# A change to a kernel

A Trainium2 kernel in raw Bass. Each change is traced through the code before it is run; then its result is given, and at the end why.

## The inputs

From the reference program:

~~~python
D_MODEL = 1024
BATCH = 1
SEQ = 256
DEPTH = 2
N_MIXERS = 2
D_FF = 2816
HG_HEADS = 8
HG_KEY = D_MODEL // HG_HEADS
HG_VAL = D_MODEL // HG_HEADS
HG_CHUNK = 64
FOX_HEADS = 16
FOX_HEAD_DIM = D_MODEL // FOX_HEADS
Q_BLOCK = 128
N_HG_LAYERS = (DEPTH + 1) // 2
N_FOX_LAYERS = DEPTH // 2
EPS = 1e-6
MASK_VALUE = -1e30
MIN_GATE = 1e-30
DEPTH_2 = 1
CHUNK = 64
SB_HEADS = 8
SB_HEAD_DIM = 64
SB_WIDTH = SB_HEADS * SB_HEAD_DIM
DA_HEADS = 4
DA_HEAD_DIM = 64
DA_V_DIM = 2 * DA_HEAD_DIM
DA_QK_WIDTH = DA_HEADS * 2 * DA_HEAD_DIM
DA_V_WIDTH = DA_HEADS * DA_V_DIM
N_SUB = 3
NEG = -1e30
IN_SIZES = (SB_WIDTH, SB_WIDTH, SB_WIDTH, DA_QK_WIDTH, DA_QK_WIDTH, DA_V_WIDTH, D_MODEL, D_MODEL)
IN_WIDTH = sum(IN_SIZES)
IN_SPLITS = tuple(int(v) for v in np.cumsum(IN_SIZES)[:-1])
_drawn_inputs = setup_inputs
def setup_inputs(seed=0):
    out = dict(first_inputs(seed))
    for name, value in second_inputs(seed + 1).items():
        if name != "x":
            out[name + "_2"] = value
    return out
def setup_inputs(seed=0):
    import zlib
    import numpy as np
    out = dict(_drawn_inputs(seed))
    spreads = {}
    factors = {'fox_q_norm_g': 7.245,
     'fox_k_norm_g': 8.0,
     'b_ada_2': 4.715,
     'da_lambda_q1_2': 40.574,
     'da_lambda_k1_2': 64.0,
     'da_lambda_q2_2': 2.96,
     'da_subln_2': 12.908}
    for name, (base, spread) in spreads.items():
        noise = np.random.default_rng([zlib.crc32(name.encode()), seed]).standard_normal(out[name].shape)
        drawn = base * np.exp(spread * noise) if base else spread * noise
        out[name] = __import__('jax').numpy.asarray(drawn.astype(out[name].dtype))
    for name, factor in factors.items():
        out[name] = (out[name] * factor).astype(out[name].dtype)
    return out
~~~

## The kernel

This version passes the check below. Parts that the changes do not touch are left out, as marked.

~~~python
import math
from contextlib import ExitStack
import numpy as np
import concourse.bass as bass
import concourse.mybir as mybir
from concourse.alu_op_type import AluOpType as ALU
F32 = mybir.dt.float32
F32R = mybir.dt.float32r
U8 = mybir.dt.uint8
ACT = mybir.ActivationFunctionType
AX_X = mybir.AxisListType.X
P = 128
T = 256
TILES = T // P
D = 1024
KD = D // P
F = 2816
FC = 256
NF = F // FC
COLS = 512
HALF = D // COLS
SLOT = 4 * COLS
SLOTS = 4
EPS = 1e-6
HG_H = 8
FOX_H, FOX_D = 16, 64
SB_H, SB_D = 8, 64
DA_H, DA_D, DA_V = 4, 64, 128
CHUNK = 64
LAMBDA_INIT = 0.8 - 0.6 * math.exp(-0.3 * 0)
# ... lines 31 to 34 left out
RESID = (0.5, 1.0, 0.5)
ADA_W = 3 * D
ADA_U = 128
ADA_N = ADA_W // ADA_U
FOX_IN = 4 * D + FOX_H
TM_IN = 5120
UP_BANK, HT_BANK, SMALL_BANK = 4, 6, 7
CONSTS = ("ident", "ones", "cum", "neg_suffix", "neg_ones", "before", "before_add", "no_mask", "causal_add")
LEVELS = (0, 64, 32, 16, 8, 4, 2, 1)
def shape_tables():
    i, j = np.arange(P)[:, None], np.arange(P)[None, :]
    t = {
        "ident": (i == j) * 1.0, "ones": np.ones((P, P)), "cum": (i <= j) * 1.0,
# ... lines 48 to 52 left out
    levels = []
    for h in LEVELS:
        same = (i // (2 * h) == j // (2 * h)) & (i % (2 * h) < h) & (j % (2 * h) >= h) if h else i == j
        levels.append(same)
    levels = np.concatenate(levels, axis=1).astype(np.float32)
# ... lines 58 to 60 left out
        for first, n, at in ((0, P, 0), (P, T, P)):
# ... lines 62 to 65 left out
    def __init__(self, kind, chunks, filled, seen, name, turned=None, norm=None):
        self.kind, self.chunks, self.filled = kind, chunks, tuple(filled)
        self.ffn, self.kept = seen["ffn"], seen["kept"]
        self.result = seen["result"]
        self.name, self.turned, self.norm = name, turned, norm
def plan():
    filled, stages = [0] * SLOTS, []
    seen = {"ffn": 0, "kept": 0, "result": 0}
    def add(kind, chunks, **more):
# ... lines 75 to 102 left out
        self.engine, self.sem, self.n = engine, sem, 0
# ... lines 104 to 113 left out
def build(nc, a, out):
# ... lines 115 to 117 left out
    with ctx:
        def sb(name, shape, dtype=F32):
            return ctx.enter_context(nc.sbuf_tensor(name, shape, dtype))
        def sem(name):
            return ctx.enter_context(nc.semaphore(name))
# ... lines 123 to 126 left out
        w_hi = sb("w_hi", [P, SLOTS, SLOT], F32R)
        w_lo = sb("w_lo", [P, SLOTS, SLOT], F32R)
        gate = sb("gate", [P, TILES, FC])
        hidden = sb("hidden", [P, TILES, FC])
        hT_hi = sb("hT_hi", [P, 2, T], F32R)
# ... lines 132 to 138 stand in the diff
        mod_gate = sb("mod_gate", [P, 3, KD])
        c_silu = sb("c_silu", [P, KD])
        lb = sb("lb", [P, 6, HG_H])
        small = sb("small", [P, 512])
# ... lines 143 to 149 stand in the diff
        ident = C["ident"]
        ROWS_A = 116
# ... lines 152 to 157 left out
        n_ss, n_std, n_rstd = small[:, 0:4], small[:, 4:8], small[:, 8:12]
        eps_col = small[:, 12:13]
# ... lines 160 to 166 stand in the diff
                                        for i in range(4))
        d_ss, d_std, d_rstd = (small[:, 464 + 8 * i:472 + 8 * i] for i in range(3))
        def region(at, *shape):
            n = math.prod(shape)
            r = arena[:, at:at + n]
# ... lines 172 to 183 left out
        hg_p = region(0, TILES, 4 * D)
        hg_g0, hg_g1 = region(0, 2048), region(4096, 2048)
        hg_qT, hg_kT, hg_b = region(8192, 2048), region(10240, 2048), region(12288, 2048)
# ... lines 187 to 199 stand in the diff
        tm_r = [0, 1536, 5120, 6656]
# ... lines 201 to 204 left out
        split_used = [sem(f"split_used{s}") for s in range(SLOTS)]
        x_loaded = [sem("x_loaded0"), sem("x_loaded1")]
        ident_loaded, rows_loaded, consts_loaded = sem("ident_loaded"), sem("rows_loaded"), sem("consts_loaded")
        levels_loaded = sem("levels_loaded")
        small_loaded = sem("small_loaded")
        cols_turned, cols_ready = sem("cols_turned"), sem("cols_ready")
        c_ready, eps_ready, lb_exp = sem("c_ready"), sem("eps_ready"), sem("lb_exp")
        lam_sum, lam_exp, lam_one, lam_wide, lam_ready = (sem(n) for n in (
            "lam_sum", "lam_exp", "lam_one", "lam_wide", "lam_ready"))
        zf_loaded, zf_rounded, zf_split = sem("zf_loaded"), sem("zf_rounded"), sem("zf_split")
        lb_diff, levels_ready = sem("lb_diff"), sem("levels_ready")
# ... lines 216 to 219 left out
        actT_hi_ready, actT_ready = sem("actT_hi_ready"), sem("actT_ready")
# ... lines 221 to 227 stand in the diff
        gates0_done = sem("gates0_done")
# ... lines 229 to 236 left out
            "hg_f", "hg_ln", "hg_kT_ready", "hg_b_ready", "hg_zeroed"))
# ... lines 238 to 245 stand in the diff
            "fx_scored", "fx_max", "fx_exp", "fx_pT", "fx_pT_act", "fx_pT_dve", "fx_pv", "fx_gate", "fx_o"))
# ... lines 247 to 269 left out
        def acc(half, t):
            return ps[:, HALF * t + half, :]
# ... lines 272 to 274 left out
        def result_done(engine, st, t):
            if t == 0:
                engine.wait_ge(result0_done, st.result + 1)
            else:
                engine.wait_ge(split_used[3], st.filled[3] + (2 if st.kind == "ffn" else 1))
# ... lines 280 to 288 left out
        def _(sp):
# ... lines 290 to 292 left out
            def up_weights(st, c):
                w_gate, w_up, _ = ffn_w[st.ffn]
                for half, (s, n) in enumerate((first_slot(st, c), (1, st.filled[1] + c))):
# ... lines 296 to 299 left out
                    nc.sync.dma_start(to[:, :, FC:COLS], w_up[:, ks, bass.ds(c * FC, FC)]).then_inc(raw_loaded[s], 16)
            def down_weights(st, c, s, fills):
                free(s, st.filled[s] + fills)
                rows = ffn_w[st.ffn][2].rearrange("(c k p) n -> p c k n", p=P, k=2)[:, bass.ds(c, 1), :, :]
                to = raw[:, s:s + 1, :].rearrange("p c (k n) -> p c k n", k=2)
                for k in range(2):
                    nc.sync.dma_start(to[:, :, k, :], rows[:, :, k, :]).then_inc(raw_loaded[s], 16)
            def proj_pair(st, i):
                for s in range(SLOTS):
# ... lines 309 to 311 left out
                    for part in range(2):
                        ks = slice(k + 2 * part, k + 2 * part + 2)
                        nc.sync.dma_start(to[:, 2 * part:2 * part + 2, :],
                                          proj_w[st.name][:, ks, bass.ds(c * COLS, COLS)]).then_inc(raw_loaded[s], 16)
# ... lines 316 to 348 left out
        @block.gpsimd
# ... lines 350 to 357 stand in the diff
                    .then_inc(lo_ready[s], 1)
# ... lines 359 to 364 stand in the diff
            pool.wait_ge(hg_kT_ready, 1)
            for n, h in enumerate(LEVELS[1:] + (P,)):
# ... lines 367 to 375 left out
            def ada_unit(piece, i, s):
# ... lines 377 to 383 left out
                nc.gpsimd.tensor_tensor(r[:, 0:4, :], r[:, 0:4, :], r[:, 4:8, :], ALU.add).then_inc(ada_by4, 1)
                pool.wait_ge(ada_by4, n + 1)
                nc.gpsimd.tensor_tensor(r[:, 0:2, :], r[:, 0:2, :], r[:, 2:4, :], ALU.add).then_inc(ada_by2, 1)
# ... lines 387 to 409 left out
        def _(pe):
            def three(to, hi, lo, whi, wlo, start, stop):
                nc.tensor.matmul(to, hi, whi, start=start, stop=False, skip_group_check=True)
                nc.tensor.matmul(to, hi, wlo, start=False, stop=False, skip_group_check=True)
                return nc.tensor.matmul(to, lo, whi, start=False, stop=stop, skip_group_check=True)
# ... lines 415 to 425 left out
            def tile_product(st, to, b, t, between=None):
                tok = slice(t * P, (t + 1) * P)
                for k in range(KD):
# ... lines 429 to 436 left out
                    if k % 4 == 3 and t == TILES - 1:
                        last.then_inc(split_used[s], 1)
# ... lines 439 to 450 left out
            def ffn(st):
                filled, n = st.filled, st.ffn * NF
                def up(c, s):
                    if s == 0 and positive(2 * (n + c)):
                        pe.wait_ge(hidden_ready, 2 * (n + c))
                    slot, fills = (1, filled[1] + c) if s else first_slot(st, c)
                    pe.wait_ge(lo_ready[slot], fills + 1)
                    for t in range(TILES):
                        for kk in range(4):
                            k = 4 * s + kk
                            w = slice(kk * COLS, (kk + 1) * COLS)
                            tok = slice(t * P, (t + 1) * P)
                            last = three(ps[:, UP_BANK + t, :], actT_hi[:, k, tok], actT_lo[:, k, tok],
                                         w_hi[:, slot, w], w_lo[:, slot, w], k == 0, k == KD - 1)
# ... lines 465 to 490 stand in the diff
                first_chunk(st, [ps[:, UP_BANK + t, :] for t in range(TILES)], up0_done)
# ... lines 492 to 494 left out
                turn_hidden(0)
                up(1, 1)
                down(0, True)
                with pe.Fori(2, NF - 1) as c:
                    up(c, 0)
                    turn_hidden(c - 1)
                    up(c, 1)
                    down(c - 1, False)
                up(NF - 1, 0)
# ... lines 504 to 519 stand in the diff
                filled = st.filled
                def chunk(i, b):
# ... lines 522 to 524 left out
                    for s in (2 * b, 2 * b + 1):
                        pe.wait_ge(lo_ready[s], filled[s] + i + 1)
                        for t in range(TILES):
                            tok = slice(t * P, (t + 1) * P)
# ... lines 529 to 535 left out
                        last.then_inc(split_used[s], 1)
# ... lines 537 to 543 left out
            def gate_part(st, b, half, t, to):
                s, n = 2 * b + half, st.chunks // 2
                tok = slice(t * P, (t + 1) * P)
# ... lines 547 to 551 left out
                if t == TILES - 1:
                    last.then_inc(split_used[s], 1)
# ... lines 554 to 559 left out
            def out_proj(st, src):
                turn_tile(st, src, 0)
                tile_product(st, acc(0, 0), 0, 0, lambda: turn_tile(st, src, 1))
                tile_product(st, acc(1, 0), 1, 0).then_inc(result0_done, 1)
# ... lines 564 to 580 left out
                    last = nc.tensor.matmul(ps[:, HT_BANK + k // 4, (k % 4) * P:(k % 4 + 1) * P], C["ones"],
                                            gate_diag[:, k, :], start=True, stop=True)
                last.then_inc(gate_wide, 1)
            def hgrn(st):
# ... lines 585 to 626 left out
                pe.wait_ge(hg_masked, len(LEVELS) + 1)
# ... lines 628 to 635 left out
            def fox(st):
# ... lines 637 to 639 left out
                pe.wait_ge(small_loaded, 16 * 5)
                for t in range(TILES):
                    to = ps[:, SMALL_BANK, t * FOX_H:(t + 1) * FOX_H]
# ... lines 643 to 660 stand in the diff
                    for k in range(KD):
# ... lines 662 to 670 left out
                def score(g):
                    if g:
                        pe.wait_ge(fx_max, g)
# ... lines 674 to 686 stand in the diff
                    pe.wait_ge(fx_exp, 8 * (g + 1))
                    if g == 0:
# ... lines 689 to 718 left out
                for g in range(4):
                    turn_p(g)
                    if g + 2 < 4:
                        score(g + 2)
# ... lines 723 to 729 stand in the diff
                starts = (0, 512, 1536, 2048)
# ... lines 731 to 739 left out
                def sb_scores(j):
                    if j >= 2:
                        pe.wait_ge(sb_w, 2 * (j - 1))
                    for hh in range(2):
                        rows = slice(64 * hh, 64 * hh + 64)
# ... lines 745 to 772 left out
                def gates(n):
                    for _ in range(n):
                        b, half, t = parts.pop(0)
# ... lines 776 to 789 left out
                def da_scores(h):
# ... lines 791 to 793 left out
                    for sub in range(2):
                        rows = slice(64 * sub, 64 * sub + 64)
# ... lines 796 to 832 left out
            def branch(st):
                pe.wait_ge(yd_ready, 2)
                for s in range(SLOTS):
                    pe.wait_ge(lo_ready[s], st.filled[s] + 1)
                    for t in range(TILES):
                        tok = slice(t * P, (t + 1) * P)
# ... lines 839 to 867 left out
        def _(act):
            step = InOrder(act, act_step)
            def split_hi(s, n):
                act.wait_ge(raw_loaded[s], 32 * (n + 1))
                if positive(n):
                    act.wait_ge(split_used[s], n)
                nc.scalar.copy(w_hi[:, s, :], raw[:, s, :]).then_inc(hi_ready[s], 1)
            def turn(st, b):
                act.wait_ge(turned, 4 * st.turned + b + 1)
                src, ks, tok = turned_bank(b)
# ... lines 878 to 894 left out
            def norm(st, t):
# ... lines 896 to 902 left out
                nc.scalar.activation(n_std[:, t:t + 1], n_ss[:, t:t + 1], ACT.Sqrt, bias=eps_col, scale=1.0 / D).then_inc(stds, 1)
            def post(st, t):
                i = st.result - 6
                if i < 0:
                    return
                result_done(act, st, t)
                nc.scalar.activation(junk[:, t, :].rearrange("p (h n) -> p h n", h=HALF), ps[:, HALF * t:HALF * t + HALF, :],
                                     ACT.Square, accum_out=n_ss[:, 2 + t:3 + t]).then_inc(post_sq, 1)
                act.wait_ge(post_sq, 2 * i + t + 1)
                nc.scalar.activation(n_std[:, 2 + t:3 + t], n_ss[:, 2 + t:3 + t], ACT.Sqrt, bias=eps_col, scale=1.0 / D)\
                    .then_inc(post_std, 1)
            def load_sqrt():
                nc.scalar.activation(sqrt_col, eps_col, ACT.Sqrt).then_inc(sqrt_loaded, 1)
            def second_chunk(st):
# ... lines 917 to 927 stand in the diff
                    if b == 2:
# ... lines 929 to 941 left out
            def wide(st):
                if st.norm >= 6:
                    act.wait_ge(gate_wide, st.norm - 6 + 1)
                    act.wait_ge(ada_summed, ADA_N * 3)
                    nc.scalar.copy(gate_row.rearrange("p (h n) -> p h n", h=HALF), ps[:, HT_BANK:HT_BANK + 2, :])\
                        .then_inc(gate_row_ready, 1)
# ... lines 948 to 954 stand in the diff
                    nc.scalar.activation(gate[:, 0, :], ps[:, UP_BANK, 0:FC], ACT.Silu).then_inc(gate_ready, 1)
                    act.wait_ge(split_used[1], filled[1] + c + 1)
                    nc.scalar.activation(gate[:, 1, :], ps[:, UP_BANK + 1, 0:FC], ACT.Silu).then_inc(gate_ready, 1)
# ... lines 958 to 960 left out
                with act.Fori(1, NF - 1) as c:
                    split_hi(2, filled[2] + c - 1)
                    turned_hi(c - 1)
                    split_hi(0, filled[0] + c)
                    silu(c)
                    split_hi(1, filled[1] + c + 1)
                split_hi(2, filled[2] + NF - 2)
# ... lines 968 to 986 stand in the diff
                    for b in range(2):
                        for s in ((2, 3), (0, 1))[b]:
                            split_hi(s, filled[s] + i + b)
                        act.wait_ge(proj0_done, st.kept + 2 * i + b + 1)
                        nc.scalar.copy(keep[:, 0, bass.ds((2 * i + b) * COLS, COLS)], acc(b, 0)).then_inc(kept0, 1)
# ... lines 992 to 999 left out
            def gates(st, b, t, keep, func, bank, ready):
                if t == 0:
                    act.wait_ge(gates0_done, 2 * ("hg_in", "fox_in", "tm_in").index(st.name) + b + 1)
                else:
                    act.wait_ge(split_used[2 * b + 1], st.filled[2 * b + 1] + st.chunks // 2)
                at = (st.chunks - 2 + b) * COLS
                nc.scalar.activation(keep[:, t, at:at + COLS], bank(b, t), func).then_inc(ready, 1)
            def hgrn(st):
                for b in range(4):
                    act.wait_ge(hg_turned, b + 1)
                    nc.scalar.activation(hg_qT[:, b * COLS:(b + 1) * COLS], ps[:, b, :], ACT.Silu).then_inc(hg_q, 1)
# ... lines 1011 to 1022 left out
                for n in range(len(LEVELS)):
                    g = (hg_g0, hg_g1)[n % 2]
                    act.wait_ge(hg_diff, 2 * n + 2)
                    nc.scalar.activation(g, g, ACT.Exp).then_inc(hg_decay, 1)
# ... lines 1027 to 1039 left out
            def fox(st):
# ... lines 1041 to 1043 left out
                for t in range(TILES):
                    nc.scalar.activation(fx_sq[:, t, :], fx_p[:, t, 0:2 * D], ACT.Square).then_inc(fx_squared, 1)
                act.wait_ge(fx_z, 1)
# ... lines 1047 to 1052 stand in the diff
                    gates(st, b, t, fx_p, ACT.Sigmoid, acc, fx_gate)
                for b in range(4):
# ... lines 1055 to 1070 left out
                for g in range(4):
                    act.wait_ge(fx_pT, g + 1)
                    nc.scalar.copy(fx_s[g % 2][:, 0:COLS], ps[:, 3, :]).then_inc(fx_pT_act, 1)
# ... lines 1074 to 1078 left out
            def token_mixer(st):
# ... lines 1080 to 1093 left out
                def weights(j):
# ... lines 1095 to 1097 left out
                    nc.scalar.activation(diag, diag, ACT.Exp).then_inc(sb_w, 1)
                    nc.scalar.activation(w[:, :, P:T], ps[:, 2 * (j % 2):2 * (j % 2) + 2, P:T], ACT.Exp).then_inc(sb_w, 1)
# ... lines 1100 to 1126 left out
                for h in range(DA_H):
# ... lines 1128 to 1132 left out
                    nc.scalar.copy(region(tm_r[2 * (h % 2) + 1], P + T), ps[:, 6 + h % 2, 0:P + T]).then_inc(da_pT_ready, 1)
# ... lines 1134 to 1151 left out
            nc.scalar.dma_start(ident, a["consts"][:, 0:P]).then_inc(ident_loaded, 16)
# ... lines 1153 to 1160 left out
            for v in (a["fox_q_norm_g"], a["fox_k_norm_g"]):
                for i in range(2):
                    nc.scalar.dma_start(rows_a[at:at + 1, i * FOX_D:(i + 1) * FOX_D], v).then_inc(rows_loaded, 16)
# ... lines 1164 to 1172 stand in the diff
            act.wait_ge(eps_ready, 1)
            load_sqrt()
            after_out(None, stages[0])
            act.wait_ge(cols_ready, 1)
            nc.scalar.activation(c_silu[:, :], c_cols, ACT.Silu).then_inc(c_ready, 1)
# ... lines 1178 to 1184 stand in the diff
                nxt = following[id(st)]
                if st.kind == "ffn":
                    ffn(st)
# ... lines 1188 to 1208 left out
        def _(dve):
            step = InOrder(dve, dve_step)
            def split_lo(s, n):
                dve.wait_ge(hi_ready[s], n + 1)
                nc.vector.tensor_tensor(w_lo[:, s, :], raw[:, s, :], w_hi[:, s, :].bitcast(F32), ALU.subtract)\
                    .then_inc(lo_ready[s], 1)
            def turn(st, b):
                dve.wait_ge(actT_hi_ready, 4 * st.turned + b + 1)
                src, ks, tok = turned_bank(b)
                lo, hi = actT_lo[:, ks, tok], actT_hi[:, ks, tok].bitcast(F32)
# ... lines 1219 to 1263 left out
            def residual(st, t):
                if st.result < 6:
                    result_done(dve, st, t)
                    for half in range(HALF):
                        at = x[:, t, half * COLS:(half + 1) * COLS]
                        last = nc.vector.scalar_tensor_tensor(at, acc(half, t), 1.0 if st.kind == "out" else 0.5, at,
                                                              ALU.mult, ALU.add)
                        if half == 0:
                            step.mark(last)
                    step.wait()
                    last.then_inc(x_ready, 1)
                else:
                    dve.wait_ge(post_std, 2 * (st.result - 6) + t + 1)
                    step(nc.vector.reciprocal(n_rstd[:, 2 + t:3 + t], n_std[:, 2 + t:3 + t]))
                    for half in range(HALF):
                        at = slice(half * COLS, (half + 1) * COLS)
                        step.mark(nc.vector.scalar_tensor_tensor(xn[:, t, at], acc(half, t), n_rstd[:, 2 + t:3 + t],
                                                                 gate_row[:, at], ALU.mult, ALU.mult))
                    step.wait()
                    nc.vector.tensor_tensor(x[:, t, :], x[:, t, :], xn[:, t, :], ALU.add).then_inc(x_ready, 1)
            def second_chunk(st):
# ... lines 1285 to 1296 stand in the diff
                for b in range(1, 4):
# ... lines 1298 to 1313 left out
            def ffn(st):
                filled, n = st.filled, st.ffn * NF
                def turned_lo(c):
                    dve.wait_ge(hT_hi_ready, st.ffn * (NF - 1) + c + 1)
                    nc.vector.tensor_tensor(hT_lo[:, :, :], ps[:, HT_BANK, :].rearrange("p (f t) -> p f t", f=2),
                                            hT_hi[:, :, :].bitcast(F32), ALU.subtract).then_inc(hT_ready, 1)
                def product(c):
                    for t in range(TILES):
                        dve.wait_ge(gate_ready, 2 * (n + c) + t + 1)
                        nc.vector.tensor_tensor(hidden[:, t, :], gate[:, t, :], ps[:, UP_BANK + t, FC:COLS], ALU.mult)\
                            .then_inc(hidden_ready, 1)
# ... lines 1325 to 1327 left out
                with dve.Fori(1, NF - 1) as c:
                    split_lo(2, filled[2] + c - 1)
                    turned_lo(c - 1)
                    split_lo(0, filled[0] + c)
                    product(c)
                    split_lo(1, filled[1] + c + 1)
                split_lo(2, filled[2] + NF - 2)
# ... lines 1335 to 1349 stand in the diff
                    for b in range(2):
                        for s in ((2, 3), (0, 1))[b]:
                            split_lo(s, filled[s] + i + b)
                        dve.wait_ge(split_used[2 * b + 1], filled[2 * b + 1] + i + 1)
                        nc.vector.tensor_copy(keep[:, 1, bass.ds((2 * i + b) * COLS, COLS)], acc(b, 1)).then_inc(kept1, 1)
# ... lines 1355 to 1358 left out
            def hgrn(st):
                dve.wait_ge(consts_loaded, 16)
                dve.wait_ge(levels_ready, 1)
# ... lines 1362 to 1376 left out
                nc.vector.tensor_copy(small[:, 501:502], eps_col).then_inc(hg_kT_ready, 1)
# ... lines 1378 to 1381 left out
                    step.mark(nc.vector.tensor_tensor_scan(hg_b[:, at], C["ones"], hg_sc_flat[:, at], 0.0, ALU.mult, ALU.add))
                step.wait()
                nc.vector.tensor_copy(small[:, 502:503], eps_col).then_inc(hg_b_ready, 1)
                spans = LEVELS[1:] + (P,)
                def halves(r, h):
                    return r.rearrange("p (n two h) -> p n two h", two=2, h=h)
                def diffs(n):
# ... lines 1389 to 1396 left out
                    else:
                        nc.vector.tensor_tensor(g[:, :, 1, :], second, r, ALU.subtract).then_inc(hg_diff, 1)
                    nc.vector.tensor_tensor(g[:, :, 0, :], r, first, ALU.subtract).then_inc(hg_diff, 1)
# ... lines 1400 to 1403 left out
                def masked(n):
# ... lines 1405 to 1417 left out
                    nc.vector.tensor_copy(small[:, 503:504], eps_col).then_inc(hg_masked, 1)
# ... lines 1419 to 1430 left out
                for t in range(TILES):
                    dve.wait_ge(hg_sq, t + 1)
                    n = slice(t * HG_H, (t + 1) * HG_H)
                    nc.vector.tensor_reduce(h_ss[:, n], hg_g0[:, t * D:(t + 1) * D].rearrange("p (g n) -> p g n", n=P),
                                            AX_X, ALU.add).then_inc(hg_mean, 1)
# ... lines 1436 to 1450 left out
                split_lo(3, nxt.filled[3])
                for b in range(4):
                    turn(by_name["hg_out"], b)
            def fox(st):
# ... lines 1455 to 1467 stand in the diff
                    qk = fx_p[:, t, 0:2 * D].rearrange("p (g n) -> p g n", n=FOX_D)
                    nc.vector.tensor_tensor(qk, qk, f_rstd[:, 32 * t:32 * t + 32].unsqueeze(2).to_broadcast([P, 32, FOX_D]),
# ... lines 1470 to 1516 left out
                for t in range(TILES):
                    dve.wait_ge(fx_gate, 4)
                    o = fx_p[:, t, 2 * D:3 * D]
                    nc.vector.tensor_tensor(o, o, fx_p[:, t, 3 * D:4 * D], ALU.mult).then_inc(src_ready, 1)
                for b in range(4):
                    turn(by_name["fox_out"], b)
            def token_mixer(st):
# ... lines 1524 to 1586 left out
                nc.vector.tensor_reduce(d_ss, region(tm_r[2], 8, DA_V), AX_X, ALU.add).then_inc(yd_mean, 1)
# ... lines 1588 to 1594 left out
                for b in range(2):
                    dve.wait_ge(yd_hi, b + 1)
                    nc.vector.scalar_tensor_tensor(actT_lo[:, 4 + 2 * b:6 + 2 * b, :], ps[:, b, :].rearrange("p (k t) -> p k t", k=2),
                                                   subln_s_col, actT_hi[:, 4 + 2 * b:6 + 2 * b, :].bitcast(F32), ALU.mult,
                                                   ALU.subtract).then_inc(yd_ready, 1)
            def branch(st):
                dve.wait_ge(tm_gates, 2)
                for half in range(HALF):
                    for s in (2 * half, 2 * half + 1):
                        dve.wait_ge(split_used[s], st.filled[s] + 1)
# ... lines 1605 to 1631 left out
            nc.vector.tensor_tensor(lb[:, 0, :], lb_cols, lb_cols, ALU.subtract).then_inc(lb_diff, 1)
            dve.wait_ge(lb_exp, 1)
            step(nc.vector.reciprocal(lb[:, 2, :], lb[:, 1, :]))
            step(nc.vector.tensor_tensor(lb[:, 3, :], lb[:, 1, :], lb[:, 2, :], ALU.mult))
            step(nc.vector.tensor_tensor(lb[:, 4, :], lb[:, 3, :], lb[:, 3, :], ALU.subtract))
# ... lines 1637 to 1650 stand in the diff
                if st.kind == "ffn":
                    ffn(st)
# ... lines 1653 to 1683 left out
~~~

## The check

Each version is built for the chip and then run in the instruction-level simulator with its race detector on. The run must end, and the outputs must be finite and agree with the reference within bounds. A version can fail by a data race, a semaphore race, a deadlock, NaN or inf, wrong values, a read of memory that it has not written, or a refusal by the build. The simulator fills memory that was never written with NaN and refuses most reads of bytes that still belong to an earlier tile.

## Change 1, to the kernel above

~~~diff
--- before.py
+++ after.py
@@ -132,7 +132,6 @@
         hT_lo = sb("hT_lo", [P, 2, T], F32R)
         arena = sb("arena", [P, 17408])
         consts = sb("consts_sb", [P, len(CONSTS) * P])
-        levels = sb("levels_sb", [P, len(LEVELS) * P], U8)
         cols = sb("cols", [P, 192])
         modc = sb("modc", [P, 3, 3, KD])
         mod_scale = sb("mod_scale", [P, 3, KD])
@@ -143,7 +142,9 @@
         zf_raw = sb("zf_raw", [P, KD, FOX_H])
         zf_hi = sb("zf_hi", [P, KD, FOX_H], F32R)
         zf_lo = sb("zf_lo", [P, KD, FOX_H], F32R)
-        one_row = sb("one_row", [1, 328])
+        one_row = sb("one_row", [1, FOX_H + 8])
+        hT_last_hi = sb("hT_last_hi", [P, 2, P], F32R)
+        hT_last_lo = sb("hT_last_lo", [P, 2, P], F32R)
         ps = ctx.enter_context(nc.psum_tensor("ps", [P, 8, COLS], F32))
         C = {n: consts[:, i * P:(i + 1) * P] for i, n in enumerate(CONSTS)}
         causal_wide = consts[:, 7 * P:9 * P]
@@ -160,7 +161,9 @@
         lam_col, neg_lam_col, q_g8_col, subln_s_col = (small[:, 13 + i:14 + i] for i in range(4))
         sqrt_col = small[:, 17:18]
         f_ss, f_std, f_rstd = small[:, 32:96], small[:, 96:160], small[:, 160:224]
-        f_e, f_lf = (small[:, 224 + 32 * i:256 + 32 * i].rearrange("p (t h) -> p t h", t=2) for i in range(2))
+        f_e = small[:, 224:256].rearrange("p (t h) -> p t h", t=2)
+        f_lf = small[:, 256:512].rearrange("p (t c) -> p t c", t=2)
+        f_lf4 = f_lf.rearrange("p t (q c) -> p t q c", q=4)
         f_nmax, f_sum, f_rinv, f_max = (small[:, 32 + 32 * i:64 + 32 * i] for i in range(4))
         h_ss, h_std, h_rstd = (small[:, 352 + 16 * i:368 + 16 * i] for i in range(3))
         d_max, d_nmax, d_sum, d_rinv = (small[:, 400 + 16 * i:416 + 16 * i].rearrange("p (h n) -> p h n", h=DA_H)
@@ -187,13 +190,18 @@
         hg_sc = region(14336, TILES, HG_H, P)
         hg_sc_flat = region(14336, 2048)
         levels_raw = region(14336, len(LEVELS) * P)
+        levels = hidden.rearrange("p t f -> p (t f)")[:, 0:len(LEVELS) * P // 4].bitcast(U8)
+        lam_row = arena[0:1, 8192:8192 + 4 * SB_D]
+        fox_b = one_row[0:1, 0:FOX_H]
+        lam_one_col, lam_sums, lam_exps = (one_row[0:1, FOX_H + a:FOX_H + b] for a, b in ((0, 1), (1, 3), (3, 5)))
         hg_cross = region(16384, HG_H, P)
         hg_o = region(4096, TILES, D)
         fx_p = region(0, TILES, 4 * D)
         fx_sq = region(8192, TILES, 2 * D)
         fx_qT, fx_kT = region(8192, KD, T), region(10240, KD, T)
         fx_s = [region(0, 1536), region(4096, 1536)]
-        fx_negc = gate[0:FOX_H, 0, :]
+        fx_negc = hT_lo[:, 0, :]
+        fx_pick = hT_lo[:, 1, 0:FOX_H]
         tm_p = region(0, TILES, TM_IN)
         tm_qaT, tm_kaT, tm_qdT, tm_kdT = (region(10240 + 1024 * i, 4, T) for i in range(4))
         tm_bias = region(14336, DA_H, P + T)
@@ -221,7 +229,7 @@
         up0_done = sem("up0_done")
         gate_ready, hidden_ready = sem("gate_ready"), sem("hidden_ready")
         hT_turned, hT_hi_ready, hT_ready = sem("hT_turned"), sem("hT_hi_ready"), sem("hT_ready")
-        hT0_used, hT_last_hi, hT_last_ready = sem("hT0_used"), sem("hT_last_hi"), sem("hT_last_ready")
+        hT_last_rounded, hT_last_ready = sem("hT_last_rounded"), sem("hT_last_ready")
         result0_done = sem("result0_done")
         proj0_done = sem("proj0_done")
         kept0, kept1 = sem("kept0"), sem("kept1")
@@ -238,8 +246,8 @@
         hg_diff, hg_decay, hg_kmul, hg_qmul, hg_scored, hg_masked = (sem(n) for n in (
             "hg_diff", "hg_decay", "hg_kmul", "hg_qmul", "hg_scored", "hg_masked"))
         hg_out, hg_sq, hg_mean, hg_std, hg_gate = (sem(n) for n in ("hg_out", "hg_sq", "hg_mean", "hg_std", "hg_gate"))
-        fx_z, fx_sp, fx_lf, fx_c, fx_negc_ready = (sem(n) for n in (
-            "fx_z", "fx_sp", "fx_lf", "fx_c", "fx_negc_ready"))
+        fx_z, fx_sp, fx_lf, fx_c, fx_negc_hi, fx_negc_ready = (sem(n) for n in (
+            "fx_z", "fx_sp", "fx_lf", "fx_c", "fx_negc_hi", "fx_negc_ready"))
         fx_squared, fx_mean, fx_std, fx_normed, fx_turned, fx_qT_ready, fx_kT_ready = (sem(n) for n in (
             "fx_squared", "fx_mean", "fx_std", "fx_normed", "fx_turned", "fx_qT_ready", "fx_kT_ready"))
         fx_scored, fx_max, fx_exp, fx_pT, fx_pT_act, fx_pT_dve, fx_pv, fx_gate, fx_o = (sem(n) for n in (
@@ -350,8 +358,6 @@
         def _(pool):
             step = InOrder(pool, pool_step)
             nc.gpsimd.memset(eps_col, EPS).then_inc(eps_ready, 1)
-            pool.wait_ge(levels_loaded, 16)
-            nc.gpsimd.tensor_copy(levels[:, :], levels_raw).then_inc(levels_ready, 1)
             def split_lo(s, n):
                 pool.wait_ge(hi_ready[s], n + 1)
                 nc.gpsimd.tensor_tensor(w_lo[:, s, :], raw[:, s, :], w_hi[:, s, :].bitcast(F32), ALU.subtract)\
@@ -359,6 +365,9 @@
             def split_gate_weights(st):
                 for s in (2, 3):
                     split_lo(s, st.filled[s] + st.chunks // 2 - 1)
+            pool.wait_ge(levels_loaded, 16)
+            pool.wait_ge(hT_turned, NF + 1)
+            nc.gpsimd.tensor_copy(levels, levels_raw).then_inc(levels_ready, 1)
             split_gate_weights(by_name["hg_in"])
             pool.wait_ge(hg_b_ready, 1)
             nc.gpsimd.memset(hg_sc_flat, 0.0).then_inc(hg_zeroed, 1)
@@ -465,26 +474,31 @@
                         if s == 1 and t == 0:
                             last.then_inc(up0_done, 1)
                     last.then_inc(split_used[slot], 1)
-                def turn_hidden(c, halves=[ps[:, HT_BANK, f * T:(f + 1) * T] for f in range(2)]):
+                def turn_hidden(c):
                     pe.wait_ge(hidden_ready, 2 * (n + c + 1))
                     for f in range(2):
                         for t in range(TILES):
-                            last = nc.tensor.transpose(halves[f][:, t * P:(t + 1) * P],
+                            last = nc.tensor.transpose(ps[:, HT_BANK, f * T + t * P:f * T + (t + 1) * P],
                                                        hidden[:, t, f * P:(f + 1) * P], ident)
+                    last.then_inc(hT_turned, 1)
+                def turn_hidden_tile(c, t):
+                    pe.wait_ge(hidden_ready, 2 * (n + c) + t + 1)
+                    for f in range(2):
+                        last = nc.tensor.transpose(ps[:, HT_BANK + t, f * P:(f + 1) * P], hidden[:, t, f * P:(f + 1) * P],
+                                                   ident)
                     last.then_inc(hT_turned, 1)
                 def down(c, start):
                     pe.wait_ge(hT_ready, st.ffn * (NF - 1) + c + 1)
                     pe.wait_ge(lo_ready[2], filled[2] + c + 1)
                     for f in range(2):
-                        last = down_half(2, f, start)
+                        for t in range(TILES):
+                            last = down_half(2, f, t, start and f == 0)
                     last.then_inc(split_used[2], 1)
-                def down_half(s, f, start, tiles=range(TILES), stop=False):
-                    for t in tiles:
-                        tok = slice(t * P, (t + 1) * P)
-                        for half in range(HALF):
-                            w = slice(f * D + half * COLS, f * D + (half + 1) * COLS)
-                            last = three(acc(half, t), hT_hi[:, f, tok], hT_lo[:, f, tok], w_hi[:, s, w],
-                                         w_lo[:, s, w], start and f == 0, stop)
+                def down_half(s, f, t, start=False, stop=False, hi=hT_hi, lo=hT_lo, at=0):
+                    tok = slice((t - at) * P, (t - at + 1) * P)
+                    for half in range(HALF):
+                        w = slice(f * D + half * COLS, f * D + (half + 1) * COLS)
+                        last = three(acc(half, t), hi[:, f, tok], lo[:, f, tok], w_hi[:, s, w], w_lo[:, s, w], start, stop)
                     return last
                 if n:
                     pe.wait_ge(hidden_ready, 2 * n)
@@ -504,16 +518,19 @@
                 turn_hidden(NF - 2)
                 up(NF - 1, 1)
                 pe.wait_ge(hT_ready, (st.ffn + 1) * (NF - 1))
+                turn_hidden_tile(NF - 1, 0)
                 pe.wait_ge(lo_ready[2], filled[2] + NF - 1)
-                down_half(2, 0, False).then_inc(hT0_used, 1)
-                turn_hidden(NF - 1, [ps[:, HT_BANK + f, 0:T] for f in range(2)])
-                down_half(2, 1, False).then_inc(split_used[2], 1)
                 pe.wait_ge(lo_ready[3], filled[3] + 2)
                 for t in range(TILES):
                     for f in range(2):
-                        if t == 0:
-                            pe.wait_ge(hT_last_ready, 2 * st.ffn + f + 1)
-                        last = down_half(3, f, False, (t,), f == 1)
+                        last = down_half(2, f, t)
+                    if t == 0:
+                        turn_hidden_tile(NF - 1, 1)
+                    else:
+                        last.then_inc(split_used[2], 1)
+                    pe.wait_ge(hT_last_ready, 2 * st.ffn + t + 1)
+                    for f in range(2):
+                        last = down_half(3, f, t, stop=f == 1, hi=hT_last_hi, lo=hT_last_lo, at=t)
                     last.then_inc(split_used[3] if t else result0_done, 1)
                 turn_next(st, 0)
             def proj(st):
@@ -643,18 +660,18 @@
                     tok = slice(t * P, (t + 1) * P)
                     for k in range(KD):
                         three(to, actT_hi[:, k, tok], actT_lo[:, k, tok], zf_hi[:, k, :], zf_lo[:, k, :], k == 0, False)
-                    last = nc.tensor.matmul(to, C["ones"][0:1, :], one_row[0:1, 0:FOX_H], start=False, stop=True,
+                    last = nc.tensor.matmul(to, C["ones"][0:1, :], fox_b, start=False, stop=True,
                                             skip_group_check=True)
                 last.then_inc(fx_z, 1)
                 gate_chunk(st, 0)
-                pe.wait_ge(fx_lf, 1)
-                to = ps[0:FOX_H, HT_BANK, 0:T]
+                pe.wait_ge(fx_lf, 4)
+                to = ps[:, HT_BANK, 0:T]
                 nc.tensor.matmul(to[:, 0:P], f_lf[:, 0, :], C["cum"], start=True, stop=True)
                 nc.tensor.matmul(to[:, P:T], f_lf[:, 0, :], C["ones"], start=True, stop=False)
                 nc.tensor.matmul(to[:, P:T], f_lf[:, 1, :], C["cum"], start=False, stop=True).then_inc(fx_c, 1)
                 for half in range(2):
                     gate_part(st, 1, half, 0, acc(1, 0))
-                pe.wait_ge(fx_negc_ready, 1)
+                pe.wait_ge(fx_negc_ready, 2)
                 for kind in (1, 0):
                     if kind == 0:
                         pe.wait_ge(fx_gate, 3)
@@ -674,13 +691,13 @@
                     for hh in range(4):
                         h = fox_head(g, hh)
                         rows = slice(64 * (h % 2), 64 * (h % 2) + 64)
-                        sel = ident[0:FOX_H, h:h + 1].to_broadcast([FOX_H, P])
+                        sel = fx_pick[rows, h:h + 1].to_broadcast([64, P])
                         for qb, to in ((0, ps[:, 0, hh * P:(hh + 1) * P]),
                                        (1, ps[:, 1 + hh // 2, (hh % 2) * T:(hh % 2 + 1) * T])):
                             keys = slice(0, (qb + 1) * P)
                             nc.tensor.matmul(to, fx_qT[rows, h // 2, qb * P:(qb + 1) * P], fx_kT[rows, h // 2, keys],
                                              start=True, stop=False, skip_group_check=True)
-                            last = nc.tensor.matmul(to, sel, fx_negc[:, keys], start=False, stop=True,
+                            last = nc.tensor.matmul(to, sel, fx_negc[rows, keys], start=False, stop=True,
                                                     skip_group_check=True)
                     last.then_inc(fx_scored, 1)
                 def turn_p(g):
@@ -723,7 +740,7 @@
                     weigh(g)
             def token_mixer(st):
                 pe.wait_ge(lam_one, 1)
-                nc.tensor.matmul(ps[:, SMALL_BANK, 0:1], C["ones"][0:1, :], one_row[0:1, 320:321], start=True, stop=True)\
+                nc.tensor.matmul(ps[:, SMALL_BANK, 0:1], C["ones"][0:1, :], lam_one_col, start=True, stop=True)\
                     .then_inc(lam_wide, 1)
                 wait_kept(st)
                 pe.wait_ge(lam_ready, 1)
@@ -917,11 +934,12 @@
                 if st.kind == "ffn":
                     split_hi(3, st.filled[3])
             def after_ffn(st, nxt):
-                for t in range(TILES):
-                    post(st, t)
+                post(st, 0)
                 if nxt is None:
+                    post(st, 1)
                     return
                 norm(nxt, 0)
+                post(st, 1)
                 turn(nxt, 0)
                 norm(nxt, 1)
                 for b in range(1, 4):
@@ -948,7 +966,7 @@
             def ffn(st):
                 filled, n = st.filled, st.ffn * NF
                 def turned_hi(c):
-                    act.wait_ge(hT_turned, n + c + 1)
+                    act.wait_ge(hT_turned, st.ffn * (NF + 1) + c + 1)
                     nc.scalar.copy(hT_hi[:, :, :], ps[:, HT_BANK, :].rearrange("p (f t) -> p f t", f=2)).then_inc(hT_hi_ready, 1)
                 def silu(c):
                     act.wait_ge(up0_done, n + c + 1)
@@ -968,19 +986,19 @@
                 turned_hi(NF - 2)
                 split_hi(3, filled[3] + 1)
                 silu(NF - 1)
+                def last_hi(t):
+                    act.wait_ge(hT_turned, st.ffn * (NF + 1) + NF + t)
+                    if t:
+                        act.wait_ge(result0_done, st.result + 1)
+                    nc.scalar.copy(hT_last_hi[:, :, :], ps[:, HT_BANK + t, 0:2 * P].rearrange("p (f t) -> p f t", f=2))\
+                        .then_inc(hT_last_rounded, 1)
+                last_hi(0)
                 nxt = following[id(st)]
                 if nxt is not None:
                     split_hi(0, nxt.filled[0])
+                    split_hi(1, nxt.filled[1])
                 load_sqrt()
-                act.wait_ge(hT_turned, n + NF)
-                for f in range(2):
-                    if f == 0:
-                        act.wait_ge(hT0_used, st.ffn + 1)
-                    else:
-                        act.wait_ge(split_used[2], filled[2] + NF - 1)
-                    nc.scalar.copy(hT_hi[:, f, :], ps[:, HT_BANK + f, 0:T]).then_inc(hT_last_hi, 1)
-                if nxt is not None:
-                    split_hi(1, nxt.filled[1])
+                last_hi(1)
             def proj(st, keep):
                 filled = st.filled
                 def pair(i):
@@ -1047,6 +1065,8 @@
                 step(nc.scalar.activation(f_e, ps[:, SMALL_BANK, 0:2 * FOX_H].rearrange("p (t h) -> p t h", t=2), ACT.Abs))
                 step(nc.scalar.activation(f_e, f_e, ACT.Exp, scale=-1.0))
                 nc.scalar.activation(f_e, f_e, ACT.Ln, bias=1.0).then_inc(fx_sp, 1)
+                act.wait_ge(fx_c, 1)
+                nc.scalar.mul(fx_negc, ps[:, HT_BANK, 0:T], -1.0).then_inc(fx_negc_hi, 1)
                 act.wait_ge(fx_mean, 2)
                 nc.scalar.activation(f_std, f_ss, ACT.Sqrt, bias=eps_col, scale=1.0 / FOX_D).then_inc(fx_std, 1)
                 for b, t in ((0, 0), (0, 1), (1, 0)):
@@ -1164,9 +1184,9 @@
                 at += 1
             nc.scalar.dma_start(rows_a[at:at + 1, :], a["da_subln_2"]).then_inc(rows_loaded, 16)
             nc.scalar.dma_start(rows_b[0:72, :], a["b_ada_2"].rearrange("l (k p) -> (l k) p", p=P)).then_inc(rows_loaded, 16)
-            nc.scalar.dma_start(one_row[0:1, 0:FOX_H], a["fox_b_f"]).then_inc(small_loaded, 16)
+            nc.scalar.dma_start(fox_b, a["fox_b_f"]).then_inc(small_loaded, 16)
             for i, v in enumerate(("q1", "k1", "q2", "k2")):
-                nc.scalar.dma_start(one_row[0:1, 64 + 64 * i:128 + 64 * i], a[f"da_lambda_{v}_2"]).then_inc(small_loaded, 16)
+                nc.scalar.dma_start(lam_row[:, DA_D * i:DA_D * (i + 1)], a[f"da_lambda_{v}_2"]).then_inc(small_loaded, 16)
             nc.scalar.dma_start(zf_raw[:, :, :], tiled(a["fox_w_in"][0])[:, :, 4 * D:FOX_IN]).then_inc(zf_loaded, 16)
             nc.scalar.dma_start(consts[:, P:], a["consts"][:, P:]).then_inc(consts_loaded, 16)
             nc.scalar.dma_start(levels_raw, a["levels"]).then_inc(levels_loaded, 16)
@@ -1178,7 +1198,7 @@
             act.wait_ge(lb_diff, 1)
             nc.scalar.activation(lb[:, 1, :], lb[:, 0, :], ACT.Exp).then_inc(lb_exp, 1)
             act.wait_ge(lam_sum, 2)
-            nc.scalar.activation(one_row[0:1, 323:325], one_row[0:1, 321:323], ACT.Exp).then_inc(lam_exp, 1)
+            nc.scalar.activation(lam_exps, lam_sums, ACT.Exp).then_inc(lam_exp, 1)
             act.wait_ge(zf_loaded, 16)
             nc.scalar.copy(zf_hi[:, :, :], zf_raw[:, :, :]).then_inc(zf_rounded, 1)
             for st in stages:
@@ -1285,12 +1305,17 @@
                 if st.kind == "ffn":
                     split_lo(3, st.filled[3])
             def after_ffn(st, nxt):
+                if st.result < 6:
+                    residual(st, 0)
+                    last_lo(st, 1)
+                else:
+                    last_lo(st, 1)
+                    residual(st, 0)
                 if nxt is None:
-                    residual(st, 0)
                     residual(st, 1)
                     return
-                residual(st, 0)
                 norm(nxt, 0)
+                split_lo(1, nxt.filled[1])
                 residual(st, 1)
                 turn(nxt, 0)
                 norm(nxt, 1)
@@ -1335,15 +1360,14 @@
                 turned_lo(NF - 2)
                 split_lo(3, filled[3] + 1)
                 product(NF - 1)
+                last_lo(st, 0)
                 nxt = following[id(st)]
                 if nxt is not None:
                     split_lo(0, nxt.filled[0])
-                for f in range(2):
-                    dve.wait_ge(hT_last_hi, 2 * st.ffn + f + 1)
-                    nc.vector.tensor_tensor(hT_lo[:, f, :], ps[:, HT_BANK + f, 0:T], hT_hi[:, f, :].bitcast(F32),
-                                            ALU.subtract).then_inc(hT_last_ready, 1)
-                if nxt is not None:
-                    split_lo(1, nxt.filled[1])
+            def last_lo(st, t):
+                dve.wait_ge(hT_last_rounded, 2 * st.ffn + t + 1)
+                nc.vector.tensor_tensor(hT_last_lo[:, :, :], ps[:, HT_BANK + t, 0:2 * P].rearrange("p (f t) -> p f t", f=2),
+                                        hT_last_hi[:, :, :].bitcast(F32), ALU.subtract).then_inc(hT_last_ready, 1)
             def proj(st, keep):
                 filled = st.filled
                 def pair(i):
@@ -1455,13 +1479,23 @@
                 dve.wait_ge(fx_z, 1)
                 z = ps[:, SMALL_BANK, 0:2 * FOX_H].rearrange("p (t h) -> p t h", t=2)
                 dve.wait_ge(fx_sp, 1)
-                nc.vector.scalar_tensor_tensor(f_lf, z, 0.0, f_e, ALU.min, ALU.subtract).then_inc(fx_lf, 1)
+                nc.vector.memset(f_lf4[:, :, :, FOX_H:], 0.0).then_inc(fx_lf, 1)
+                for t in range(TILES):
+                    four = [v[:, t, :].unsqueeze(1).to_broadcast([P, 4, FOX_H]) for v in (z, f_e)]
+                    nc.vector.scalar_tensor_tensor(f_lf4[:, t, :, 0:FOX_H], four[0], 0.0, four[1], ALU.min, ALU.subtract)\
+                        .then_inc(fx_lf, 1)
+                pick = f_rstd[:, 0:FOX_H]
+                step(nc.vector.tensor_reduce(pick, ident.rearrange("p (q c) -> p c q", q=4)[:, 0:FOX_H, :], AX_X, ALU.add))
+                nc.vector.tensor_copy(fx_pick, pick).then_inc(fx_lf, 1)
                 for t in range(TILES):
                     dve.wait_ge(fx_squared, t + 1)
                     nc.vector.tensor_reduce(f_ss[:, 32 * t:32 * t + 32], fx_sq[:, t, :].rearrange("p (g n) -> p g n", n=FOX_D),
                                             AX_X, ALU.add).then_inc(fx_mean, 1)
-                dve.wait_ge(fx_c, 1)
-                nc.vector.tensor_scalar(fx_negc, ps[0:FOX_H, HT_BANK, 0:T], -1.0, None, ALU.mult).then_inc(fx_negc_ready, 1)
+                dve.wait_ge(fx_negc_hi, 1)
+                for q in (1, 3):
+                    rest = fx_negc[32 * q:32 * q + 32, :]
+                    nc.vector.scalar_tensor_tensor(rest, ps[32 * q:32 * q + 32, HT_BANK, 0:T], -1.0, rest.bitcast(F32),
+                                                   ALU.mult, ALU.subtract).then_inc(fx_negc_ready, 1)
                 dve.wait_ge(fx_std, 1)
                 step(nc.vector.reciprocal(f_rstd, f_std))
                 for t in range(TILES):
@@ -1637,14 +1671,13 @@
             step(nc.vector.tensor_scalar(lb[:, 5, :], lb[:, 4, :], -1.0, 1.0, ALU.mult, ALU.add))
             dve.wait_ge(small_loaded, 16 * 5)
             for i in range(2):
-                q = one_row[0:1, 64 + 128 * i:128 + 128 * i]
-                k = one_row[0:1, 128 + 128 * i:192 + 128 * i]
-                nc.vector.tensor_tensor_reduce(q, q, k, 1.0, 0.0, ALU.mult, ALU.add, one_row[0:1, 321 + i:322 + i])\
+                q, k = (lam_row[:, DA_D * n:DA_D * (n + 1)] for n in (2 * i, 2 * i + 1))
+                nc.vector.tensor_tensor_reduce(q, q, k, 1.0, 0.0, ALU.mult, ALU.add, lam_sums[:, i:i + 1])\
                     .then_inc(lam_sum, 1)
             dve.wait_ge(zf_rounded, 1)
             nc.vector.tensor_tensor(zf_lo[:, :, :], zf_raw[:, :, :], zf_hi[:, :, :].bitcast(F32), ALU.subtract).then_inc(zf_split, 1)
             dve.wait_ge(lam_exp, 1)
-            nc.vector.scalar_tensor_tensor(one_row[0:1, 320:321], one_row[0:1, 323:324], LAMBDA_INIT, one_row[0:1, 324:325],
+            nc.vector.scalar_tensor_tensor(lam_one_col, lam_exps[:, 0:1], LAMBDA_INIT, lam_exps[:, 1:2],
                                            ALU.add, ALU.subtract).then_inc(lam_one, 1)
             for st in stages:
                 nxt = following[id(st)]
~~~

### Trace

**Step 1, the hunks in order.**
- `levels` loses its own buffer and becomes a U8 view of `hidden`.
- `one_row` shrinks to 24 floats. `hT_last_hi` and `hT_last_lo` are added.
- `f_lf` grows to `small[:, 256:512]`, viewed as t=2, q=4, c=32.
- `lam_row` sits at `arena[0:1, 8192:8448]`. `fx_negc` and `fx_pick` sit in `hT_lo`.
- Semaphores: `hT_last_rounded` and `fx_negc_hi` are new; `hT0_used` and semaphore `hT_last_hi` are gone.
- Pool: the levels copy now also waits for `hT_turned`.
- PE ffn: the last chunk is turned per tile into banks 6 and 7, and consumed per tile.
- PE fox: 128-row `fx_c`, and score bias over 64 rows.
- ACT: `post` order, `last_hi`, and the negation into `fx_negc`.
- DVE: `last_lo`, `split_lo(1, ...)` moved, four-fold `f_lf`, the pick, and the residual rows.
- Prologue: lambda views.

**Step 2, space and names.** Removed: 1024 bytes for levels and 1312 − 96 = 1216 for `one_row`. Added: 2 × 1024 = 2048. The net is −192 bytes per partition. The old semaphore `hT_last_hi` is renamed, so the tile of that name is not shadowed. `one_row` columns are 0..15 bias, 16 lambda, 17..18 sums and 19..20 exps, all inside 24.

**Step 3, PE counts in ffn.** NF = 11. `turn_hidden` runs for c = 0..9, giving 10 increments of `hT_turned`; two tile turns make 12. `turned_hi(c)` waits `12*ffn + c + 1`: 1 at first, 6 at c=5, 10 at c=9. `last_hi(t)` waits `12*ffn + 11 + t`: 11, then 12. In ffn 1 the base is 12. The counts agree. `hT_hi_ready` and `hT_ready` advance 10 per ffn, as `st.ffn * (NF - 1)` says.

**Step 4, does the per-tile tail deadlock?** PE turns tile 0 after `hidden_ready` 2(n+10)+1. ACT `last_hi(0)` follows `silu(NF - 1)`, and DVE `last_lo(st, 0)` follows `product(NF - 1)`. PE runs slot 2 for t=0, turns tile 1, waits `hT_last_ready` 2·ffn+1, runs slot 3 and raises `result0_done`. ACT `last_hi(1)` waits only for that and turn 12. DVE for `st.result < 6` runs `residual(st, 0)`, which needs `result0_done`, then `last_lo(st, 1)`. For later results `last_lo(st, 1)` comes first, since `post(st, 0)` follows ACT's `last_hi(1)`. PE then gets 2·ffn+2. No cycle.

**Step 5, moved splits.** ACT now does `split_hi(1, nxt.filled[1])` before `last_hi(1)`. It needs the raw load and `split_used[1]`, raised by `up(NF - 1, 1)`, already issued ahead of the tail. The SP `free` body is left out. DVE does `split_lo(1, ...)` after `norm(nxt, 0)`; ACT's norm comes after the split of slot 1, so `hi_ready[1]` arrives. `post(st, 1)` after `norm(nxt, 0)` needs slot 3 released, which PE does after `last_lo(st, 1)`; DVE does that before its norm.

**Step 6, overwrites of the last-chunk buffers.** `last_hi(1)` rewrites `hT_last_hi` after `result0_done`, raised by the final tile-0 matmul; matmuls complete in program order. DVE's tile-0 read was awaited by PE through `hT_last_ready`. `last_lo(st, 1)` inherits this through `hT_last_rounded`. `at=t` makes `tok` 0:128 both times. Bank 6 is rewritten after `hT_ready` reaches 10·(ffn+1). Tile 1 uses bank 7, so ACT and DVE reading bank 6 do not collide. `stop=f == 1` closes each accumulator once, and `start and f == 0` opens each once.

**Step 7, levels inside `hidden`.** Size: 256 floats are 1024 bytes, equal to 8 × 128. Could the copy land while ffn 0 still uses `hidden`? `pool.wait_ge(hT_turned, NF + 1)` is 12, both final turns, and the second of these follows the last `product`. DVE waits `levels_ready` in `hgrn`; its later `product` writes follow its mask reads on the same queue, with PE's own chain between them. The raw levels now stay longer at arena 14336. DVE's entry wait precedes its own writes there, and Pool's `memset` comes after the copy. The first norm is not printed as waiting on `levels_ready`, so in the passing code its scratch could not overlap that range unraced.

**Step 8, `lam_row`.** Bytes 8192.. lie past `hg_p` (0..8191). ACT waits `lam_sum` 2 before any stage, so `hg_qT` writes follow the DVE reads. Scratch regions at lines 172 to 183 are left out, and `after_out(None, stages[0])` runs between load and read. Whether `junk` or another early region covers 8192 cannot be seen; this stays a risk.

**Step 9, fox bias values.** The memset clears columns 16..31 of each 32, and two writes fill 0..15. With the pick copy `fx_lf` reaches 4, the awaited number. The 128-row product gives c in each quadrant. ACT writes rounded −c everywhere; DVE turns quadrants 1 and 3 into −c minus that rounded value. `pick[p, h]` is 1 when p mod 32 = h, so rows 0..63 or 64..127 sum hi and lo of head h. The value is right. Both operands are F32R written as such, and both start at partition 0 or 64.

**Step 10, fox hazards.** `step` closes reduce-to-copy on `pick`. The later `reciprocal(f_rstd, ...)` follows `fx_negc_hi`, reached only after `fx_lf` 4. ACT and DVE take bank 6 in turn through `fx_negc_hi`; PE waits `fx_negc_ready` 2. Each DVE instruction has one PSUM input, with starts at 32 or 96 on both operands. `small` 352..511 carries hgrn statistics used earlier and attention statistics used later.

**Step 11, does ACT's new `fx_c` wait hang?** PE needs `gate_chunk(st, 0)` first. ACT's lines from `fx_sp` to `gates` are printed and contain no split, so the splits that chunk needs come earlier. DVE's reductions need only the squares, already issued. No cycle.

**Step 12, weighing.** No printed line fails. The riskiest printed access is the levels copy over `hidden`, closed by `pool.wait_ge(hT_turned, NF + 1)`. Left over are the unseen arena map around 8192 and builder acceptance of the F32-to-U8 bitcast and the broadcast F32R stationary. The forecast is a pass, with a data race on `lam_row` as the likeliest alternative.

Verdict before the run: it passes the check (chance of passing: 72 in 100).

### Result

The version passed the check.

## Why change 1 passed

A near version failed with a data race:

~~~text
PsumBankConflict: PSUM bank conflict (core 0): PE WRITE(ps) and the earlier PE WRITE(ps) both use PSUM bank 0, partitions 0-31, and nothing orders them: the earlier instruction is PE instruction #3812 and engine PE is only synchronized with PE instructions through #3787. PSUM collision: two Tensor Engine matmuls from different row tiles (stationary operands at SBUF partitions 64 and 0, tiling mode 64x128) write the same PSUM bank quadrant (partitions 0-127 and 0-127) without ordering. The PE array runs different row tiles of one tiling mode concurrently; on trn2 this is NRT error 1004 (PSUM_COLLISION) at 4 or more fp32 columns per matmul and silently wrong sums at 1-2 columns.
[cut]
~~~

From that version to this one (the hunks that bear on the fault; 7 others are left out):

~~~diff
--- before.py
+++ after.py
@@ -201,6 +201,6 @@
         fx_qT, fx_kT = region(8192, KD, T), region(10240, KD, T)
         fx_s = [region(0, 1536), region(4096, 1536)]
-        fx_negc = hT_lo[0:FOX_C, 0, :]
-        fx_pick = hT_lo[0:FOX_C, 1, 0:FOX_H]
+        fx_negc = hT_lo[:, 0, :]
+        fx_pick = hT_lo[:, 1, 0:FOX_H]
         tm_p = region(0, TILES, TM_IN)
         tm_qaT, tm_kaT, tm_qdT, tm_kdT = (region(10240 + 1024 * i, 4, T) for i in range(4))
@@ -692,5 +692,5 @@
                         h = fox_head(g, hh)
                         rows = slice(64 * (h % 2), 64 * (h % 2) + 64)
-                        sel = fx_pick[:, h:h + 1].to_broadcast([FOX_C, P])
+                        sel = fx_pick[rows, h:h + 1].to_broadcast([64, P])
                         for qb, to in ((0, ps[:, 0, hh * P:(hh + 1) * P]),
                                        (1, ps[:, 1 + hh // 2, (hh % 2) * T:(hh % 2 + 1) * T])):
@@ -698,5 +698,5 @@
                             nc.tensor.matmul(to, fx_qT[rows, h // 2, qb * P:(qb + 1) * P], fx_kT[rows, h // 2, keys],
                                              start=True, stop=False, skip_group_check=True)
-                            last = nc.tensor.matmul(to, sel, fx_negc[:, keys], start=False, stop=True,
+                            last = nc.tensor.matmul(to, sel, fx_negc[rows, keys], start=False, stop=True,
                                                     skip_group_check=True)
                     last.then_inc(fx_scored, 1)
~~~

The easiest place to break was the order of row tiles on PE in `score`. Each score region takes two back-to-back matmuls: one with `fx_qT[rows, ...]`, then one with the stationary `sel`, both into the same bank, with no wait between. For odd heads `rows` starts at partition 64.

The near version built `sel = fx_pick[:, h:h + 1].to_broadcast([FOX_C, P])`: `FOX_C` rows from partition 0. The value of `FOX_C` is not printed; the message's mode 64x128 gives a 64-row tile. The message reports stationary operands at partitions 64 and 0, mode 64x128, writing bank 0 unordered. The pair is likely an odd head's query product and its bias.

Here `sel = fx_pick[rows, h:h + 1].to_broadcast([64, P])` with `fx_negc[rows, keys]` keeps both matmuls of a region on one row tile. The four-fold `f_lf4`, the folded `pick` and the loop `for q in (1, 3)` supply hi and lo terms in either half.

The rule is in the message, and the skill's PSUM page agrees: different row tiles may not write one bank at the same time. The starting kernel took `ident[0:FOX_H, ...]`, 16 rows. Likely that is another tiling mode, outside the message's "different row tiles of one tiling mode". Heads within a group share bank 0 as well; `fox_head` is left out, so their parity order rests on the run.

On a chip. No chip run of this version is shown, and a pass in the simulator leaves that open.

The trace in hindsight. The forecast was right. Step 9 came nearest: "both start at partition 0 or 64" holds the deciding fact, but it was used for values and legality. No step compared the row tile of `sel` with that of the `fx_qT` matmul before it, and step 12 named the levels copy as riskiest, so the real risk was passed over.

One detail is false: step 8 says "Bytes 8192..", but `arena` is F32, so 8192 and the 0..8191 of `hg_p` are float columns; the conclusion that `lam_row` lies past `hg_p` stands. Recounted: −192 bytes net, 12 `hT_turned` increments per ffn, `fx_lf` 1 + 2 + 1 = 4, `fx_negc_ready` 2.

Step 7 on the first norm, step 8 on the arena around 8192, step 5 on `free` and step 11 on `gate_chunk` rested on left-out lines. The pass settles in the simulator the `lam_row` doubt and builder acceptance of the U8 view and the broadcast F32R stationary.

To carry over. When a change alters the rows or start partition of a small-K stationary operand, compare its row tile and tiling mode with the other matmuls into the same PSUM bank; PE issue order alone does not keep different row tiles of one tiling mode apart.
